# A change to a kernel

A Trainium2 kernel in raw Bass. Each change is traced through the code before it is run; then its result is given, and at the end why.

## The inputs

From the reference program:

~~~python
D_MODEL = 1024
BATCH = 1
SEQ = 256
DEPTH = 2
GRID_W = 64
CTX_LEN = 256
D_MIX = D_MODEL
HEAD_DIM = 64
ATT_W = D_MIX // 2
N_HEADS = ATT_W // HEAD_DIM
N_KV_HEADS = 2
GQA_GROUP = N_HEADS // N_KV_HEADS
KV_W = N_KV_HEADS * HEAD_DIM
CONV_W = D_MIX // 4
FOUR_W = D_MIX - ATT_W - CONV_W
FOUR_HEADS = 4
FOUR_HEAD_DIM = FOUR_W // FOUR_HEADS
CONV_K = 31
WINDOW = 128
BLOCK = 128
ROPE_BASE = 10000.0
EPS = 1e-6
NEG_INF = -1e30
SPLITS = (ATT_W, KV_W, KV_W, ATT_W, CONV_W, CONV_W, CONV_W, FOUR_W, FOUR_W)
IN_W = ATT_W + 2 * KV_W + ATT_W + 3 * CONV_W + 2 * FOUR_W
DEPTH_2 = 1
ROPE_THETA = 10000.0
RMS_EPS = 1e-6
Q_BLOCK = 128
A_HEADS = 8
A_KV_HEADS = 2
IDX_HEADS = 4
IDX_DIM = 64
TOPK_MAX = 256
B_PATTERNS = ((128, 1), (512, 4), (2048, 16))
B_N_GROUPS = 3
B_HEADS = 8
MEM_LEN = 256
M_HEADS = 4
M_HEAD_DIM = 128
BRANCH_WIDTH = 512
N_BRANCHES = 3
MOE_GROUPS = 4
EXPERTS_PER_GROUP = 4
N_EXPERTS = 16
MOE_TOPK = 2
EXPERT_HIDDEN = 512
IN_WIDTH = 6212
def setup_inputs(seed=0):
    out = dict(first_inputs(seed))
    for name, value in second_inputs(seed + 1).items():
        if name != "x":
            out[name + "_2"] = value
    return out
def setup_inputs(seed=0):
    import zlib
    import numpy as np
    out = dict(_drawn_inputs(seed))
    spreads = {}
    factors = {'attn_sink': 8.0,
     'conv_b': 3.333,
     'conv_ln_g': 4.75,
     'conv_ln_b': 3.989,
     'b_four': 4.503,
     'g_mem_2': 8.0,
     'b_gate_2': 2.725,
     'b_group_2': 29.84,
     'b_sub_2': 43.792,
     'g_final_2': 7.774,
     'g_ffn_2': 6.942}
    for name, (base, spread) in spreads.items():
        noise = np.random.default_rng([zlib.crc32(name.encode()), seed]).standard_normal(out[name].shape)
        drawn = base * np.exp(spread * noise) if base else spread * noise
        out[name] = jnp.asarray(drawn.astype(out[name].dtype))
    for name, factor in factors.items():
        out[name] = (out[name] * factor).astype(out[name].dtype)
    return out
~~~

## The kernel

This version passes the check below. Parts that the changes do not touch are left out, as marked.

~~~python
from contextlib import ExitStack
import numpy as np
import concourse.bass as bass
from concourse import mybir
ALU = mybir.AluOpType
ACT = mybir.ActivationFunctionType
AX = mybir.AxisListType
F32 = mybir.dt.float32
P = 128
D = 1024
KT = D // P
SEQ = 256
TT = SEQ // P
DEPTH = 2
HEADS, KVH, HD = 8, 2, 64
# ... lines 16 to 22 left out
CB, CA, KK, VV, QQ, FU, GA, GC, GF = 0, 2, 4, 5, 6, 10, 12, 16, 18
IN1 = 20
AQ, AK, IQ, IK, BQ, BK, AV, BV = 0, 4, 5, 7, 8, 20, 35, 36
MQ = (32, 33, 34, 48)
IN2 = 49
MK, MV = IN2, IN2 + 4
ROPED2 = list(range(32))
AT = {t: t for t in ROPED2} | {MQ[i]: 32 + i for i in range(4)} | {MK + i: (37, 39, 36, 38)[i] for i in range(4)}
ADA = 24
ROPED1 = [KK, QQ, QQ + 1, QQ + 2, QQ + 3]
FIRST1 = [CB, CB + 1, CA, CA + 1, *ROPED1, GF, VV, FU, FU + 1, GF + 1]
TILES1 = [t for t in FIRST1 if t not in (VV, FU, FU + 1)]
GATES = IN1 - len(FIRST1)
FIRST_PAIRED = (4 + FIRST1.index(KK)) // 2
# ... lines 37 to 54 left out
def fill_of(layer, what, x):
    n = ADA_BLOCKS + len(FILLS[0]) * layer + FILLS[layer].index((what, x))
    if layer:
        return n, n % 2, n - 1
    bank = 1 if what == "ada" or x == GATES - 1 else 0
    before = [fill_of(0, *f)[0] for f in FILLS[0][:n - ADA_BLOCKS] if (f[0] == "ada") == bank]
    return n, bank, before[-1] + 1 if before else ADA_BLOCKS - 1 + bank
NORM_ORDER = (((0, 1),), ((0,), (1,)))
PAIRED = ((KK, QQ), (QQ + 1, QQ + 2), (QQ + 3, GF))
# ... lines 64 to 76 stand in the diff
FIRST_V = (4 + 14 + 4 * 8 + 6 + 2 * (KT + 2) + IN1 + BV) // 2
PADDED = N_HEAD_BLOCKS + N_HEAD_BLOCKS % 2
UNIT = 2
SLOTS = 6
BASE = PADDED // UNIT
PAIR_UNITS = 12
PAIRS = N_EXP // 2
N_UNITS = BASE + PAIRS * PAIR_UNITS
# ... lines 85 to 113 left out
for _name, _w in [("cos", 256), ("sin", 256), ("dft0", 256), ("dft1", 256), ("bc", 128), ("bs", 128),
# ... lines 115 to 125 left out
def constants():
# ... lines 127 to 141 left out
    def rope(c, table, half, pos_of):
        d = i % 32
        freq = f(10000.0) ** (-np.arange(half, dtype=f) / f(half))
        ang = (pos_of[d // half][:, tok].astype(f) * freq[d % half][:, None]).astype(f)
        c[:, slice(*table["cos"])] = np.cos(ang)
        c[:, slice(*table["sin"])] = np.sin(ang) * np.where(i % HD < 32, -1, 1)[:, None]
# ... lines 148 to 170 left out
def build(nc, w_stream, ada_in, x_in, mem_in, cols_in, wfour_in, wsmall_in, c0_in, c1_in, c2_in, slots_in, mv_kept, mem_kept, slots, rows, out):
    ctx = ExitStack()
    with ctx:
        def sb(name, shape):
            return ctx.enter_context(nc.sbuf_tensor(name, shape, F32))
        def sem(name):
            return ctx.enter_context(nc.semaphore(name))
        ring = sb("ring", [P, SLOTS, UNIT, KT * P])
        X = sb("X", [P, 2, KT, SEQ])
        H = sb("H", [P, 2, KT, SEQ])
        PR = sb("PR", [P, 2 * IN1, SEQ])
        UN = sb("UN", [P, 4352])
        Y = sb("Y", [P, 16, SEQ])
        NB = sb("NB", [P, 2048])
        RS, RI, SA = (NB[:, n:n + 512] for n in (0, 512, 1024))
        RT = NB[:, 1536:2048].rearrange("p (b n) -> p b n", b=2)
# ... lines 187 to 196 left out
        SQ = sb("SQ", [P, 2, 512])
# ... lines 198 to 202 left out
        MORE = sb("MORE", [P, 2048])
# ... lines 204 to 240 left out
        E1 = PR.rearrange("p t n -> p (t n)")
# ... lines 242 to 253 left out
        YG = [Y.rearrange("p t n -> p (t n)")[:, q * D:(q + 1) * D] for q in range(4)]
# ... lines 255 to 262 left out
        T_IN = Y.rearrange("p t n -> p (t n)").rearrange("p (q k n) -> p q k n", q=4, k=4)
        T_IN = [T_IN[:, q, :, :] for q in range(4)]
        T_OUT = SP[:, 4 * 772:].rearrange("p (q k n) -> p q k n", q=3, k=4)
        T_OUT = [FT, *(T_OUT[:, q, :, :] for q in range(3))]
        V_T = [SP[:, 3072 * g:3072 * (g + 1)].rearrange("p (q k n) -> p q k n", q=3, k=4) for g in range(2)]
        V_T = [[x[:, q, :, :] for q in range(3)] for x in V_T]
        V_T.append([x.rearrange("p (k n) -> p k n", k=4) for x in (MORE[:, 0:1024], MORE[:, 1024:2048], X1[:, 1024:2048])])
        V_S = H[:, 1, :, :].rearrange("p k n -> p (k n)").rearrange("p (q k n) -> p q k n", q=4, k=4)
# ... lines 271 to 276 stand in the diff
        for whole, tiles in ((RO, (("logits", 20), ("place", 16), ("weight1", 16), ("weight2", 16), ("d", 5), ("e", 5), ("gap", 4),
                                   ("group", 4), ("is_top_g", 4), ("count_g", 4), ("top_g", 1), ("sum", 1))),
                             (UN[:, 4096:4352], (("is_top", 16), ("count", 16), ("first", 16), ("rest", 16), ("second", 16),
                                                 ("both", 16), ("top_1", 4), ("top_2", 4), ("w1", 1), ("w2", 1)))):
            n = 0
            for name, w in tiles:
                RF[name] = whole[:, n:n + TT * w].rearrange("p (t n) -> p t n", t=TT)
                n += TT * w
        lin = [ctx.enter_context(nc.psum_tensor(f"lin{i}", [P, 512], F32)) for i in range(2)]
        aux = [ctx.enter_context(nc.psum_tensor(f"aux{i}", [P, 512], F32)) for i in range(2)]
        sc = ctx.enter_context(nc.psum_tensor("sc", [P, 2, 1024], F32))
        Y1, X0, H1 = (x.rearrange("p k n -> p (k n)") for x in (Y, X[:, 0, :, :], H[:, 1, :, :]))
        ASIDE = {
            0: UN[:, 0:2048], 1: UN[:, 2048:4096], 2: SP[:, 0:2048], 3: SP[:, 2048:4096], 4: SP[:, 4096:6144],
            5: E1[:, 6144:8192], 6: E1[:, 8192:10240], 7: CW[:, 0:2048], 8: CW[:, 2048:4096], 9: MORE[:, 0:2048], 10: X1[:, 0:2048],
            11: Y1[:, 0:2048], 12: Y1[:, 2048:4096], 19: H1[:, 0:2048], 20: NB[:, 0:2048], 21: X0[:, 0:2048]}
        SPLIT = (SQ.rearrange("p b n -> p (b n)"), E1[:, 3584:4608])
        split_in = sem("split_in")
        aside_in = {n: sem(f"aside_in{n}") for n in ASIDE}
        ADA0 = [x.rearrange("p (k n) -> p k n", n=512) for x in (
            Y1[:, 0:2048], Y1[:, 2048:4096], *(E1[:, a:a + 2048] for a in range(0, 10240, 2048)), MORE[:, 0:2048])]
# ... lines 298 to 301 left out
        unit_in = [sem(f"unit_in{i}") for i in range(SLOTS)]
        unit_free = sem("unit_free")
        def place_of(n):
# ... lines 305 to 309 left out
            slot = (BASE + place - RING_AT) % SLOTS
            return ring[:, slot, :, :].rearrange("p b n -> p (b n)"), unit_in[slot], len(range(slot, BASE, SLOTS)) + n // PLACES + 1
# ... lines 312 to 318 left out
        aux_ready, aux_taken = sem("aux_ready"), sem("aux_taken")
        scores_ready, scores_taken = sem("scores_ready"), sem("scores_taken")
# ... lines 321 to 328 left out
        weights_mixed, tokens_mixed, half_in = (sem(n) for n in ("weights_mixed", "tokens_mixed", "half_in"))
        quarter_made, quarter_read, quarter_added = (sem(n) for n in ("quarter_made", "quarter_read", "quarter_added"))
# ... lines 331 to 358 left out
        def t1(name):
            return cb[:, slice(*C1[name])]
        def t2(name):
            return cb[:, slice(*C2[name])]
        def in_banks(n):
            return sc[:, n % 2, 0:SEQ], aux[n % 2][:, 0:SEQ], sc[:, (n + 1) % 2, 512:512 + SEQ]
        def out_banks(p):
            return lin[p % 2][:, 0:SEQ], sc[:, p % 2, 0:SEQ], sc[:, p % 2, 512:512 + SEQ]
        def out_at(p, product):
            x = p % 2
            return 14 * (p // 2) + {1: 1 + x, 5: 3 + x, 2: 5 + x, 6: 7 + x, 7: 9 + x, 3: 11 + x, 4: 13 + x}[product]
        def out_final(t):
# ... lines 371 to 376 stand in the diff
        def g_at(c, x, product):
            return G_PART + 14 * c + {1: 1, 2: 3, 6: 5, 5: 7, 7: 9, 3: 11, 4: 13}[product] + x
        def g_read(c, x, product):
            return G_READ + 10 * c + {1: 1, 6: 3, 5: 5, 7: 7, 4: 9}[product] + x
        def g_added(c, x, product):
            return G_ADDED + 6 * c + {2: 1, 5: 3, 3: 5}[product] + x
        def gate_unit(c, x):
            return FIRST_GATE + 2 * c + x + 3 * (c // 2)
# ... lines 385 to 387 left out
        def GT(t, b):
            n = 3 * t + b
            return H[:, 1, 2 + n, :] if n < 6 else Y[:, 6 + n, :] if n < EARLY else PR[:, n, :]
        def item(q, ks, mask, vs, bank, scale, sink=None, to=None, qs=None):
            return dict(qs=qs or [q], ks=ks, mask=mask, vs=vs, bank=bank, scale=scale, sink=sink, to=to,
                        w=sum(k.shape[-1] for k in ks))
        HALVES = [slice(0, HD), slice(HD, P)]
        def layer_items(layer):
            found = []
            for s in range(2 if layer == 0 else 1):
                for j in range(4):
                    for t in range(TT):
                        c = slice(t * P, (t + 1) * P)
                        for g, rows in enumerate(HALVES):
                            if s == 0:
                                ks, mask, chunks = [P1[rows, KK, :, :].rearrange("p s n -> p (s n)")], t1(f"band{t}"), range(4)
                            else:
                                ks, mask, chunks = [P1[rows, KK, 1, :]], t1("band0")[:, 256:512], (2, 3)
# ... lines 406 to 409 left out
        def branch_a():
            return [item(PR[rows, AT[AQ] + j, t * P:(t + 1) * P], [PR[rows, AT[AK], 0:P * (t + 1)]], MA[:, t, 0:P * (t + 1)],
                         [AVT[:, x, rows] for x in range(t + 1)], (rows, slice(0, P)), HD ** -0.5,
                         to=Y[:, j, t * P:(t + 1) * P])
# ... lines 414 to 416 left out
        def branch_b():
            return [item(None, [PR[rows, AT[BK] + 4 * g + j, t * P if g else 0:(t + 1) * P if g else SEQ] for g in range(3)],
                         t2(f"dil{t}"),
# ... lines 420 to 424 left out
        def branch_m():
            return [item(PR[:, AT[MQ[h]], t * P:(t + 1) * P], [PR[:, AT[MK + h], :]], t2("zero"),
                         [MVT[:, x, h * P:(h + 1) * P] for x in range(TT)], (slice(0, P), slice(t * P, (t + 1) * P)), P ** -0.5,
                         to=Y[:, 8 + h, :])
# ... lines 429 to 436 left out
        IDX_TURN = first["abm"]
# ... lines 438 to 449 left out
        block = ctx.enter_context(nc.Block())
        @block.tensor
        def _(pe):
# ... lines 453 to 462 left out
            def aux_bank(key=None):
                n = at["aux"]
                if n >= 2:
                    pe.wait_ge(aux_taken, n - 1)
# ... lines 467 to 488 left out
            def product(dst, rhs, wait_k=None, order=range(KT)):
# ... lines 490 to 497 left out
            def unit_of_pair():
                u = at["block"] // UNIT
                at["block"] += UNIT
                at["owed"], at["open"] = at["owed"] + at["open"], 0
                pe.wait_ge(unit_in[u % SLOTS], 16 * (u // SLOTS + 1))
                return ring[:, u % SLOTS, :, :]
            def quarter(dst, left, right, start=True):
                for i in range(4):
                    m = mm(dst, left[:, i * P:(i + 1) * P], right[:, i, :], start=start and i == 0, stop=i == 3, skip_group_check=True)
                    if i < 3:
                        frees(m)
                return m
            def paired_in(n):
                w, (s1, s2, s4) = unit_of_pair(), S_IN[n]
                lo, hi = LO_HI
                t1, t3, t2, t4 = T_IN
# ... lines 514 to 537 left out
            def paired_out(first_p):
                couple = (first_p, first_p + 1)
                hi, lo = LO_HI
                t1, t3, t2, t4 = T_OUT
# ... lines 542 to 785 left out
            for layer in range(DEPTH):
                L = f"l{layer}"
                ns = 2 if layer == 0 else 1
                for t in TILES1[4:] if layer == 0 else TILES1:
# ... lines 790 to 796 left out
                    if layer == 0 and t == GF:
                        pe.wait_ge(consts_in, 3 * 16)
                        for l in range(DEPTH):
                            if l == 0:
                                pe.wait_ge(quarter_added, 3 * (len(PAIRED) - 1))
                                mm(sc[:, l, 512:1024], t1("bc"), wfour[:, l, :, :], start=True, stop=True).then_inc(four_ready, 1)
                            mm(lin_bank(("four", l))[:, :], t1("bs"), wfour[:, l, :, :], start=True, stop=True).then_inc(lin_ready, 1)
                            if l == 1:
                                pe.wait_ge(quarter_added, 3 * len(PAIRED))
                                mm(sc[:, l, 512:1024], t1("bc"), wfour[:, l, :, :], start=True, stop=True).then_inc(four_ready, 1)
# ... lines 807 to 816 left out
                for s in range(ns):
                    bank = lin_bank((L, "dft", s))
                    for f in range(2):
                        for t in range(TT):
                            m = mm(bank[:, f * 256:(f + 1) * 256], FT[:, s * TT + t, f * P:(f + 1) * P], t1(f"dft{t}"), start=t == 0, stop=t == 1)
# ... lines 822 to 838 left out
                for t in range(2):
                    m = mm(bank[:, 0:n], t0("ones_c"), SQ[:, t, 0:n], start=t == 0, stop=t == 1)
# ... lines 841 to 853 left out
            HB = H[:, 0].rearrange("p k (i two) -> p two k i", two=TT)
            def sixteenth(dst, left, right, start=True):
                for i in range(4):
                    m = mm(dst, left[:, i, :], right[:, i, :], start=start and i == 0, stop=i == 3, skip_group_check=True)
                    if i < 3:
                        frees(m)
                return m
            def paired_values(g):
                lo, hi = (unit_of_weights() for _ in range(2))
                s1, s3, s2, s4 = (V_S[:, q, :, :] for q in range(4))
# ... lines 864 to 870 stand in the diff
                    pe.wait_ge(quarter_added, V_ADDED + 3 * (g - 1))
                sixteenth(alpha, HB[:, 0, 0:4, :], lo[:, :, 0:SEQ]).then_inc(quarter_made, 1)
                sixteenth(beta, HB[:, 0, 4:8, :], hi[:, :, 0:SEQ]).then_inc(quarter_made, 1)
                pe.wait_ge(quarter_read, V_READ + 5 * g + 1)
                pe.wait_ge(tokens_mixed, V_TOKENS + 4)
                pe.wait_ge(weights_mixed, V_WEIGHTS + 4 * g + 3)
                sixteenth(alpha, s2, t2, start=False).then_inc(quarter_made, 1)
                sixteenth(gamma, s1, t1).then_inc(quarter_made, 1)
                pe.wait_ge(quarter_read, V_READ + 5 * g + 2)
                sixteenth(alpha, s3, lo[:, :, SEQ:512], start=False).then_inc(quarter_made, 1)
                pe.wait_ge(quarter_read, V_READ + 5 * g + 3)
                sixteenth(gamma, s4, hi[:, :, SEQ:512], start=False).then_inc(quarter_made, 1)
                pe.wait_ge(quarter_read, V_READ + 5 * g + 4)
# ... lines 884 to 893 stand in the diff
                        (lambda k: pe.wait_ge(normed["mix"], k + 1)) if t == 0 else None).then_inc(lin_ready, 1)
                if t == AV + 13:
                    pe.wait_ge(quarter_read, V_READ + 5 * 3)
                    pe.wait_ge(quarter_added, V_ADDED + 3 * 3)
                    turn_tile(("in2", AV), turn["in2", AV], 0, TT)
                if t == BQ:
                    bank = aux_bank("iw")
                    pe.wait_ge(iw_in, 1)
# ... lines 902 to 904 left out
                if t == BQ + 2:
                    pe.wait_ge(roped, 5 * DEPTH + 8)
                    pe.wait_ge(key_doubled, 1)
                    for tt in range(TT):
                        s, w = IDX_TURN + tt, P * (tt + 1)
                        pe.wait_ge(scores_taken, s - 1)
                        for h in range(4):
                            r = slice(h % 2 * HD, h % 2 * HD + HD)
                            a = h % 2 * 512 + h // 2 * w
                            m = mm(sc[:, s % 2, a:a + w], PR[r, AT[IQ] + h // 2, tt * P:(tt + 1) * P],
                                   PR[r, AT[IK], 0:w], start=True, stop=True, skip_group_check=True)
                        m.then_inc(scores_ready, 1)
            pe.wait_ge(roped, 5 * DEPTH + len(ROPED2))
            pe.wait_ge(mv_in, 16)
            pe.wait_ge(aux_taken, turn["turn", ("in2", AV)] + 1)
            pe.wait_ge(idx_mask, 1)
            def paired_gates(c):
                lo, hi = LO_HI
                h11, h12 = H[:, 0, 0:4, 0:P], H[:, 0, 0:4, P:SEQ]
                h21, h22 = H[:, 0, 4:8, 0:P], H[:, 0, 4:8, P:SEQ]
                t1, t3, t2, t4 = (G_T[:, q, :, :] for q in range(4))
                w = {}
                for x in range(2):
                    assert at["block"] // UNIT == gate_unit(c, x)
                    w[x] = unit_of_pair()
                    if c == 0 and x == 0:
                        pe.wait_ge(scores_taken, scored_first["abm"] + len(STAGES["abm"]))
                        pe.wait_ge(fill_taken, GATES_FROM + EARLY)
                        pe.wait_ge(lin_taken, at["lin"])
                    if c:
                        pe.wait_ge(quarter_added, g_added(c - 1, x, 3))
                    if c >= 2:
                        pe.wait_ge(quarter_read, g_read(c - 2, x, 4))
                    quarter(g_banks(c, x)[0], w[x][:, 0, lo], h11).then_inc(quarter_made, 1)
                for x in range(2):
                    quarter(g_banks(c, x)[1], w[x][:, 0, hi], h21).then_inc(quarter_made, 1)
                for x in range(2):
                    pe.wait_ge(quarter_read, g_read(c, x, 1))
                    pe.wait_ge(tokens_mixed, G_TOKENS + 3)
                    pe.wait_ge(weights_mixed, G_WEIGHTS + 8 * c + 3 * (x + 1))
                    quarter(g_banks(c, x)[0], G_S[x][1], t2, start=False).then_inc(quarter_made, 1)
                for x in range(2):
                    if c:
                        pe.wait_ge(quarter_read, g_read(c - 1, x, 4))
                    quarter(g_banks(c, x)[2], G_S[x][0], t1).then_inc(quarter_made, 1)
                for x in range(2):
                    pe.wait_ge(quarter_read, g_read(c, x, 6))
                    quarter(g_banks(c, x)[0], w[x][:, 1, lo], t3, start=False).then_inc(quarter_made, 1)
                for x in range(2):
                    pe.wait_ge(quarter_read, g_read(c, x, 5))
                    pe.wait_ge(weights_mixed, G_WEIGHTS + 8 * c + 7 + x)
                    quarter(g_banks(c, x)[2], G_S[x][2], h22, start=False).then_inc(quarter_made, 1)
                for x in range(2):
                    pe.wait_ge(quarter_read, g_read(c, x, 7))
                    pe.wait_ge(tokens_mixed, G_TOKENS + 4)
                    quarter(g_banks(c, x)[0], w[x][:, 1, hi], t4, start=False).then_inc(quarter_made, 1)
                at["owed"] += 2
            def early_gate(i):
                if i in GATE_STEPS:
                    n = GATES_FROM + GATE_STEPS.index(i)
                    pe.wait_ge(fill_taken, n - 1)
                    product(sc[:, n % 2, 512:512 + SEQ], lambda k: H[:, 0, k, :]).then_inc(fill_ready, 1)
# ... lines 967 to 1210 left out
        def _(act):
# ... lines 1212 to 1219 left out
            def half_turned(bank):
                n = ropes[0]
                ropes[0] += 1
                if n >= 2:
                    act.wait_ge(roped, n - 1)
                for q in range(4):
                    r = q ^ 1
                    to = RT[32 * q:32 * q + 32, n % 2, :]
                    if len(bank.shape) == 3:
                        ins = fn(to.rearrange("p (two i) -> p two i", two=TT), bank[32 * r:32 * r + 32, :, :], ACT.Copy)
                    else:
                        ins = fn(to, bank[32 * r:32 * r + 32, 0:SEQ], ACT.Copy)
                return ins
# ... lines 1233 to 1254 left out
            def attention(name, between):
# ... lines 1256 to 1258 left out
                for p in range(n_pairs + lag + 1):
                    between(2 * p)
                    for x in range(2):
# ... lines 1262 to 1269 left out
                        if p < n_pairs:
                            it, g = items[2 * p + x], first[name] + 2 * p + x
                            act.wait_ge(bias_ready, g + 1)
                            lo = 1
                            if it["sink"] is not None:
                                sinks += 1
                                act.wait_ge(sink_in, sinks)
                                lo = 0
# ... lines 1278 to 1357 left out
            for layer in range(DEPTH):
# ... lines 1359 to 1373 left out
                for t in TILES1[2:] if layer == 1 else TILES1:
# ... lines 1375 to 1392 left out
                    if layer == 0 and t == GF:
                        for l in range(DEPTH):
                            act.wait_ge(four_ready, l + 1)
                            fn(WF[:, l, 0, :, :].rearrange("p f n -> p (f n)"), sc[:, l, 512:1024], ACT.Copy).then_inc(four_taken, 1)
                            fn(WF[:, l, 1, :, :].rearrange("p f n -> p (f n)"), take()[:, :], ACT.Copy).then_inc(lin_taken, 1)
                    if layer == 0 and t in (CA, CA + 1):
                        act.wait_ge(open_ready, t - CA + 1)
                        fn(P1[:, t, 0:2, :], sc[:, t - CA, 0:512], ACT.Copy).then_inc(open_taken, 1)
# ... lines 1401 to 1438 left out
            for k in range(KT):
                act.wait_ge(aux_taken, turn["l1", "out", k] + 1)
                if k >= 2:
                    act.wait_ge(sq_added, (KT - 1) * at["sq"] + max(1, k - 2))
                elif k == 0:
                    act.wait_ge(sq_added, (KT - 1) * at["sq"])
                fn(SQ[:, k % 2, 0:SEQ], X[:, 0, k, :], ACT.Square, scale=GG[:, 1, k:k + 1])
                fn(SQ[:, k % 2, SEQ:512], X[:, 0, k, :], ACT.Square).then_inc(sq_ready, 1)
# ... lines 1447 to 1451 left out
            for t in range(IN2):
                if t == AV:
                    fn(SQ[:, 0, 0:SEQ], take()[:, 0:SEQ], ACT.Copy).then_inc(lin_taken, 1)
                elif BV <= t < BV + 12:
                    if t % 4 == 0:
# ... lines 1457 to 1459 left out
                        act.wait_ge(quarter_made, V_PART + 7 * g + 1)
                        fn(BVT[:, 0, f0], alpha, ACT.Copy).then_inc(quarter_read, 1)
                        act.wait_ge(quarter_made, V_PART + 7 * g + 3)
                        fn(BVT[:, 0, f1], alpha, ACT.Copy).then_inc(quarter_read, 1)
                        act.wait_ge(quarter_made, V_PART + 7 * g + 4)
                        if g >= 2:
                            act.wait_ge(quarter_added, V_ADDED + 3 * (g - 2) + 2)
                        fn(V_Z[:, g % 2, :], gamma, ACT.Copy).then_inc(quarter_read, 1)
                        act.wait_ge(quarter_made, V_PART + 7 * g + 5)
# ... lines 1469 to 1474 stand in the diff
                        bank, to = by_parity(bank), to.rearrange("p (two i) -> p two i", two=TT)
                    ins = fn(to[0:HD] if t == IK else to, bank[0:HD] if t == IK else bank, ACT.Copy)
                    if t == IK:
                        fn(IWT, bank[HD:HD + 4], ACT.Copy).then_inc(iw_in, 1)
                    if t in ROPED2:
                        ins = half_turned(bank)
                    ins.then_inc(lin_taken, 1)
                    if t == BQ:
                        act.wait_ge(roped, 5 * DEPTH + IK + 1)
                        fn(PR[HD:P, AT[IK], :], PR[0:HD, AT[IK], :], ACT.Copy).then_inc(key_doubled, 1)
            def early_gate(i):
                if i in GATE_STEPS:
                    n = GATES_FROM + GATE_STEPS.index(i)
                    act.wait_ge(fill_ready, n + 1)
                    fn(GT(*divmod(n - GATES_FROM, 3)), sc[:, n % 2, 512:512 + SEQ], ACT.Copy).then_inc(fill_taken, 1)
# ... lines 1490 to 1494 left out
            for c, pairs in enumerate(GATES_LATE):
# ... lines 1496 to 1505 left out
                for x in range(2):
                    act.wait_ge(quarter_made, g_at(c, x, 5))
                    if c:
                        act.wait_ge(quarter_added, g_added(c - 1, x, 5))
# ... lines 1510 to 1519 left out
                for x in range(2):
                    act.wait_ge(quarter_added, g_added(c, x, 3))
# ... lines 1522 to 1525 left out
            for k in range(KT):
                act.wait_ge(aux_taken, turn["out2", k] + 1)
                if k >= 2:
                    act.wait_ge(sq_added, (KT - 1) * at["sq"] + max(1, k - 2))
                fn(SQ[:, k % 2, 0:SEQ], X[:, 0, k, :], ACT.Square).then_inc(sq_ready, 1)
# ... lines 1531 to 1533 left out
            fn(RV[:, 0, :], sc[:, 1, 0:TT], ACT.Sqrt, bias=col("eps")).then_inc(ffn_root, 1)
            warm_up(ACT.Exp)
            act.wait_ge(ffn_scale, 1)
            for tt in range(TT):
                act.wait_ge(tk_ready, tt + 1)
                fn(TK[:, tt, :], sc[:, tt, :], ACT.Copy, scale=RV[:, 1, tt:tt + 1]).then_inc(tk_in, 1)
# ... lines 1540 to 1553 left out
            def experts(i, last=False):
# ... lines 1555 to 1559 left out
                fn(HT.rearrange("p k n -> p (k n)"), aux[0][:, :], ACT.Copy).then_inc(e_hid_in, 1)
# ... lines 1561 to 1585 left out
        def _(pool):
# ... lines 1587 to 1607 left out
            for name in ("l0", "l1"):
# ... lines 1609 to 1613 left out
                if name == "l0":
                    for n in range(4):
                        if n == 2:
                            pool.wait_ge(tokens_mixed, 8)
# ... lines 1618 to 1644 left out
        def _(dve):
# ... lines 1646 to 1659 left out
            def add_squares(ks, ns, total=SA):
                for k in ks:
# ... lines 1662 to 1668 left out
                    v.tensor_tensor(total[:, c], total[:, c] if k > 1 else SQ[:, 0, c], SQ[:, k % 2, c], ALU.add).then_inc(sq_added, 1)
# ... lines 1670 to 1684 left out
            def modulation(chunk):
# ... lines 1686 to 1690 left out
                ins.then_inc(aux_taken, 1)
                dve.wait_ge(aux_taken, at["aux"])
            def modulation_of(b):
# ... lines 1694 to 1698 left out
                v.tensor_tensor(MOD[:, 0, shift, :], bank[:, 0:2, :], wide("b_ada0", 2 * b), ALU.add)
                v.tensor_tensor(MOD[:, 0, scale, :], bank[:, 2:4, :], wide("b_ada0", KT + 2 * b), ALU.add).then_inc(aux_taken, 1)
                dve.wait_ge(aux_taken, at["aux"])
                v.scalar_tensor_tensor(out=GS[:, 2 * b:2 * b + 2, :], in0=MOD[:, 0, scale, :], scalar=1.0,
                                       in1=wide("norm_g0", 2 * b), op0=ALU.add, op1=ALU.mult).then_inc(mod_ready, 1)
                dve.wait_ge(mod_ready, b + 1)
            def gains(layer):
                for s in range(2):
# ... lines 1707 to 1716 stand in the diff
                rt, y = RT[0:x.shape[0], b, :], x
                if halves:
                    rt, y = (z.rearrange("p (two i) -> p two i", two=TT) for z in (rt, x))
                    cos, sin = by_parity(cos), by_parity(sin)
                step(v.tensor_tensor(rt, rt, sin, ALU.mult))
                n = step(v.tensor_tensor(y, y, cos, ALU.mult))
                after(n)
                v.tensor_tensor(x, x, RT[0:x.shape[0], b, :], ALU.add).then_inc(roped, 1)
            def attention(name, between=lambda i: None):
                items, lag = STAGES[name], LAG[name]
                n_pairs = len(items) // 2
                def scaled(p):
# ... lines 1729 to 1733 left out
                    for x, g in enumerate((g0, g0 + 1)):
# ... lines 1735 to 1738 left out
                def read(p):
                    for i in (2 * p, 2 * p + 1):
# ... lines 1741 to 1746 left out
                        most = SK[:, it["sink"]:it["sink"] + 1] if it["sink"] is not None else -3e38
                        v.tensor_tensor_reduce(out=buf[:, 1:1 + w], in0=sc[:, s % 2, 0:w], in1=it["mask"], scale=1.0,
                                               scalar=most, op0=ALU.add, op1=ALU.max, accum_out=st[:, 0:1]).then_inc(scores_taken, 1)
                        dve.wait_ge(scores_taken, s + 1)
                        v.tensor_scalar(st[:, 1:2], st[:, 0:1], -it["scale"], None, ALU.mult).then_inc(bias_ready, 1)
                for p in range(n_pairs + lag + 2):
# ... lines 1753 to 1756 left out
                    for q in valued(name, p - 1, n_pairs, lag):
                        it = items[2 * q]
                        v.tensor_copy(it["to"], take()[:, 0:it["to"].shape[-1]]).then_inc(aux_taken, 1)
# ... lines 1760 to 1766 left out
            for layer in range(DEPTH):
# ... lines 1768 to 1770 left out
                if layer == 0:
# ... lines 1772 to 1800 left out
                    v.tensor_tensor(T_IN[0], H[:, 1, 0:4, :], H[:, 0, 0:4, :], ALU.subtract).then_inc(tokens_mixed, 1)
                    dve.wait_ge(tokens_mixed, 1)
                    v.tensor_tensor(T_IN[1], H[:, 1, 4:8, :], H[:, 1, 0:4, :], ALU.subtract).then_inc(tokens_mixed, 1)
                    v.tensor_tensor(T_IN[2], H[:, 1, 4:8, :], T_IN[0], ALU.subtract).then_inc(tokens_mixed, 1)
                    dve.wait_ge(tokens_mixed, 3)
# ... lines 1806 to 1870 left out
                for t in range(2):
# ... lines 1872 to 1876 left out
                    v.tensor_tensor(y[:, :, SEQ - 1:NYQ:-1], y[:, :, 1:NYQ], odd, ALU.subtract).then_inc(four_odd, 1)
                    dve.wait_ge(four_odd, 2 * layer + t + 1)
                    v.tensor_tensor(y[:, :, 1:NYQ], y[:, :, 1:NYQ], odd, ALU.add).then_inc(aux_taken, 1)
# ... lines 1880 to 1885 left out
                def between(p):
# ... lines 1887 to 1893 left out
                    if layer == 0 and p == n_pairs + 2:
                        dve.wait_ge(gated, 4)
                        v.tensor_tensor(T_OUT[0], YB[:, 4:8, 1, :], YB[:, 4:8, 0, :], ALU.subtract).then_inc(tokens_mixed, 1)
# ... lines 1897 to 1904 left out
                dve.wait_ge(aux_taken, at["aux"])
                for n_gate in range(4, KT):
                    gate_by(n_gate)
                if layer == 0:
                    dve.wait_ge(gated, KT)
                    dve.wait_ge(tokens_mixed, 5)
                    v.tensor_tensor(T_OUT[2], YB[:, 0:4, 1, :], T_OUT[0], ALU.subtract).then_inc(tokens_mixed, 1)
                    v.tensor_tensor(T_OUT[1], YB[:, 0:4, 1, :], YB[:, 4:8, 1, :], ALU.subtract).then_inc(tokens_mixed, 1)
                    dve.wait_ge(tokens_mixed, 6)
                    v.tensor_tensor(T_OUT[3], YB[:, 0:4, 0, :], T_OUT[2], ALU.subtract).then_inc(tokens_mixed, 1)
                    def joined(p, product, bank, s, t, before=None):
                        dve.wait_ge(quarter_made, OUT_PART + out_at(p, product))
                        if before:
                            dve.wait_ge(quarter_read, OUT_READ + out_at(p, before))
# ... lines 1919 to 1944 left out
                    dve.wait_ge(quarter_read, OUT_READ + out_at(3, 4))
                else:
                    for t in range(KT):
                        bank = take((L, "out", t))
                        v.scalar_tensor_tensor(out=X[:, 0, t, :], in0=bank[:, 0:SEQ], scalar=MOD[:, layer, 2 * KT + t, 0:1],
                                               in1=X[:, 0, t, :], op0=ALU.mult, op1=ALU.add).then_inc(aux_taken, 1)
                        add_squares([t - 1], 2)
                    add_squares([KT - 1], 2)
            dve.wait_ge(aux_taken, at["aux"])
            for name, c, dst, gain in (("mix", slice(0, SEQ), H[:, 0], GG[:, 2, :]),
                                       ("fin1", slice(SEQ, 512), X[:, 0], col("final_g", 0, KT))):
                dve.wait_ge(lin_taken, turn[name] + 1)
                after(step(v.reciprocal(RI[:, c], RS[:, c])))
                for k in range(KT):
# ... lines 1959 to 1973 stand in the diff
                            dve.wait_ge(unit_in[u % SLOTS], 16 * (u // SLOTS + 1))
                        t1, t2, t4 = V_T[g]
                        v.tensor_tensor(t1, lo[:, :, SEQ:512], lo[:, :, 0:SEQ], ALU.subtract).then_inc(weights_mixed, 1)
                        dve.wait_ge(weights_mixed, V_WEIGHTS + 4 * g + 1)
                        v.tensor_tensor(t2, hi[:, :, SEQ:512], t1, ALU.subtract).then_inc(weights_mixed, 1)
                        v.tensor_tensor(lo[:, :, SEQ:512], hi[:, :, SEQ:512], lo[:, :, SEQ:512], ALU.subtract).then_inc(weights_mixed, 1)
                        dve.wait_ge(weights_mixed, V_WEIGHTS + 4 * g + 3)
                        v.tensor_tensor(t4, hi[:, :, 0:SEQ], t2, ALU.subtract).then_inc(weights_mixed, 1)
                    HB = H[:, 0].rearrange("p k (i two) -> p two k i", two=TT)
                    a11, a12, a21, a22 = (HB[:, tt, k:k + 4, :] for tt in range(TT) for k in (0, 4))
                    s1, s3, s2, s4 = (V_S[:, q, :, :] for q in range(4))
                    dve.wait_ge(keys_taken, 2 * DEPTH)
                    dve.wait_ge(normed["mix"], KT)
                    v.tensor_tensor(s1, a21, a22, ALU.add).then_inc(tokens_mixed, 1)
                    v.tensor_tensor(s3, a11, a21, ALU.subtract).then_inc(tokens_mixed, 1)
                    dve.wait_ge(tokens_mixed, V_TOKENS + 2)
                    v.tensor_tensor(s2, s1, a11, ALU.subtract).then_inc(tokens_mixed, 1)
                    dve.wait_ge(tokens_mixed, V_TOKENS + 3)
                    v.tensor_tensor(s4, a12, s2, ALU.subtract).then_inc(tokens_mixed, 1)
                if t == BV:
                    mixed_values(0)
                if BV <= t < BV + 12 and t % 4 == 0:
# ... lines 1996 to 1998 left out
                    dve.wait_ge(quarter_made, V_PART + 7 * g + 2)
                    dve.wait_ge(quarter_read, V_READ + 5 * g + 1)
                    v.tensor_tensor(BVT[:, 0, f0], BVT[:, 0, f0], beta, ALU.add).then_inc(quarter_added, 1)
                    if g < 2:
                        mixed_values(g + 1)
                    dve.wait_ge(quarter_read, V_READ + 5 * g + 4)
                    v.tensor_tensor(BVT[:, 1, f1], BVT[:, 1, f1], V_Z[:, g % 2, :], ALU.add).then_inc(quarter_added, 1)
                    dve.wait_ge(quarter_made, V_PART + 7 * g + 6)
                    v.tensor_tensor(BVT[:, 0, f1], BVT[:, 0, f1], gamma, ALU.add).then_inc(quarter_added, 1)
                    if g == 1:
                        g1, g3, g2, g4 = (G_T[:, q, :, :] for q in range(4))
                        h11, h12, h21, h22 = (H[:, 0, k:k + 4, a:a + P] for k in (0, 4) for a in (0, P))
                        v.tensor_tensor(g1, h12, h11, ALU.subtract).then_inc(tokens_mixed, 1)
                        v.tensor_tensor(g3, h22, h12, ALU.subtract).then_inc(tokens_mixed, 1)
                        dve.wait_ge(tokens_mixed, G_TOKENS + 1)
                        v.tensor_tensor(g2, h22, g1, ALU.subtract).then_inc(tokens_mixed, 1)
                        dve.wait_ge(tokens_mixed, G_TOKENS + 3)
                        v.tensor_tensor(g4, h21, g2, ALU.subtract).then_inc(tokens_mixed, 1)
                if t == BQ - 1:
                    v.tensor_copy(IW[:, :, 0:4], take("iw")[:, 0:8].rearrange("p (t n) -> p t n", t=TT)).then_inc(aux_taken, 1)
                    dve.wait_ge(aux_taken, at["aux"])
                if t == BQ + 1:
                    rounds = []
                    for tt in range(TT):
# ... lines 2023 to 2029 left out
                        ins.then_inc(scores_taken, 1)
                        dve.wait_ge(scores_taken, s + 1)
# ... lines 2032 to 2050 left out
            def mixed_gate(c, x, step):
                u, (lo, hi) = gate_unit(c, x), LO_HI
                w, (s1, s2, s4) = ring[:, u % SLOTS, :, :], G_S[x]
                if step == 0:
                    dve.wait_ge(unit_in[u % SLOTS], 16 * (u // SLOTS + 1))
                    if c:
                        dve.wait_ge(quarter_made, g_at(c - 1, x, 5))
                    v.tensor_tensor(s1, w[:, 1, lo], w[:, 1, hi], ALU.add).then_inc(weights_mixed, 1)
                elif step == 1:
                    v.tensor_tensor(w[:, 1, lo], w[:, 0, lo], w[:, 1, lo], ALU.subtract).then_inc(weights_mixed, 1)
                else:
                    dve.wait_ge(weights_mixed, G_WEIGHTS + 8 * c + 3 * x + 1)
# ... lines 2063 to 2076 left out
            def joined_gates(c, then):
                pairs = GATES_LATE[c]
                for x in range(2):
                    to = halves_of(pairs[x][0])[0]
# ... lines 2081 to 2083 left out
                for x in range(2):
                    to = halves_of(pairs[x][1])[1]
# ... lines 2086 to 2090 left out
                for x in range(2):
                    to = halves_of(pairs[x][0])[1]
# ... lines 2093 to 2312 left out
def kernel(**inputs):
# ... lines 2314 to 2317 left out
    halves = np.concatenate([np.arange(16) + n for n in (0, 32, 16, 48)])
    turned = np.concatenate([halves + HD * h for h in range(HEADS)])
# ... lines 2320 to 2369 left out
    for name, key in (("g_mix", "g_mix_2"), ("g_mem", "g_mem_2"), ("g_ffn", "g_ffn_2"), ("b_gate", "b_gate_2")):
# ... lines 2371 to 2407 left out
~~~

## The check

Each version is built for the chip and then run in the instruction-level simulator with its race detector on. The run must end, and the outputs must be finite and agree with the reference within bounds. A version can fail by a data race, a semaphore race, a deadlock, NaN or inf, wrong values, a read of memory that it has not written, or a refusal by the build. The simulator fills memory that was never written with NaN and refuses most reads of bytes that still belong to an earlier tile.

## Change 1, to the kernel above

~~~diff
--- before.py
+++ after.py
@@ -64,13 +64,17 @@
 QUARTER = 4 * P
 LO_HI = (slice(0, QUARTER), slice(QUARTER, 2 * QUARTER))
 FINAL = (0, 2, 1, 3, 4, 6, 5, 7)
-OUT_PART, V_PART = 7 * 3, 7 * 7
-OUT_READ, V_READ = 5 * 3, 5 * 3 + 7 * 4
-V_ADDED, V_WEIGHTS, V_TOKENS = 3 * 3, 4 * 7, 4 * 2
+OUT_PART, B_PART = 7 * 3, 7 * 7
+OUT_READ, B_READ = 5 * 3, 5 * 3 + 7 * 4
+B_ADDED, B_WEIGHTS, V_TOKENS = 3 * 3, 4 * 7, 4 * 2
+COUPLES = (BQ + 8, BK + 2, BK + 8)
+V_PART, V_READ = B_PART + 14 * len(COUPLES), B_READ + 10 * len(COUPLES)
+V_ADDED, V_WEIGHTS = B_ADDED + 6 * len(COUPLES), B_WEIGHTS + 8 * len(COUPLES)
 G_PART, G_READ, G_ADDED = V_PART + 7 * 3, V_READ + 5 * 3, V_ADDED + 3 * 3
 G_WEIGHTS, G_TOKENS = V_WEIGHTS + 4 * 3, V_TOKENS + 4
 GATES_LATE = (((8, 9), (10, 11)), ((12, 13), (14, 15)), ((16, 17), (18, 19)), ((20, 21), (22, 23)))
 MIX_ORDER = (6, 7, 4, 5, 0, 1, 2, 3)
+FIRST_IN2 = (4 + 14 + 4 * 8 + 6 + 2 * (KT + 2) + IN1) // 2
 N_HEAD_BLOCKS = DEPTH * (ADA + IN1 + KT) - 4 * ADA_BLOCKS + IN2 + 8 + ADA + 12 + KT
 FIRST_OUT = (4 + len(FIRST1) + sum(n if what == "gate" else 4 * n for what, _, _, n in SEQUENCE if what == "ada") + GATES) // 2
 FIRST_GATE = (4 + 14 + 4 * 8 + 6 + 2 * (KT + 2) + IN1 + IN2 + EARLY + 1) // 2
@@ -271,6 +275,11 @@
         G_S = [MORE[:, 512 * q:512 * (q + 1)] for q in range(4)] + [X1[:, 1024:1536], X1[:, 1536:2048]]
         G_S = [G_S[0:3], G_S[3:6]]
         G_T = NB.rearrange("p (q k n) -> p q k n", q=4, k=4)
+        Y_ALL = Y.rearrange("p t n -> p (t n)")
+        B_T = [[Y_ALL[:, 512 * (3 * x + q):512 * (3 * x + q + 1)] for q in range(3)] for x in range(2)]
+        B_T = [B_T, [[MORE[:, 512 * q:512 * (q + 1)] for q in range(3)],
+                     [MORE[:, 1536:2048], *(Y_ALL[:, a:a + 512] for a in (3072, 3584))]]]
+        B_Z = SQ[:, 0, 0:SEQ].rearrange("p (x n) -> p x n", x=2)
         G_Z = SQ[:, 0, 0:SEQ].rearrange("p (x n) -> p x n", x=2)
         V_Z = SQ[:, 1, :].rearrange("p (b n) -> p b n", b=2)
         RF = {}
@@ -371,6 +380,17 @@
             return out_at(t // 2, 4 if t % 2 else 3)
         def v_banks(g):
             return sc[:, g % 2, 0:SEQ], sc[:, g % 2, 512:512 + SEQ], aux[g % 2][:, 0:SEQ]
+        def b_banks(c, x):
+            a, b = 512 * (c % 2), 512 * ((c + 1) % 2)
+            return sc[:, x, a:a + P], aux[x][:, 0:P], sc[:, x, b:b + P]
+        def b_at(c, x, product):
+            return B_PART + 14 * c + {1: 1, 2: 3, 6: 5, 5: 7, 7: 9, 3: 11, 4: 13}[product] + x
+        def b_read(c, x, product):
+            return B_READ + 10 * c + {1: 1, 6: 3, 5: 5, 7: 7, 4: 9}[product] + x
+        def b_added(c, x, product):
+            return B_ADDED + 6 * c + {2: 1, 5: 3, 3: 5}[product] + x
+        def b_tiles(c, x):
+            return [[PR[:, AT[COUPLES[c] + 2 * x + f], tt * P:(tt + 1) * P] for tt in range(TT)] for f in range(2)]
         def g_banks(c, x):
             a, b = 512 * (c % 2), 512 * ((c + 1) % 2)
             return sc[:, x, a:a + P], lin[x][:, 0:P], sc[:, x, b:b + P]
@@ -864,7 +884,8 @@
                 t1, t2, t4 = V_T[g]
                 alpha, beta, gamma = v_banks(g)
                 if g < 2:
-                    pe.wait_ge(scores_taken, IDX_TURN + TT)
+                    pe.wait_ge(quarter_read, V_READ)
+                    pe.wait_ge(quarter_added, V_ADDED)
                     pe.wait_ge(aux_taken, at["aux"])
                 else:
                     pe.wait_ge(quarter_read, V_READ + 5 * (g - 1))
@@ -884,10 +905,49 @@
                 pe.wait_ge(weights_mixed, V_WEIGHTS + 4 * g + 4)
                 sixteenth(alpha, HB[:, 1, 4:8, :], t4, start=False).then_inc(quarter_made, 1)
                 at["owed"] += 2
+            def paired_queries(c):
+                lo, hi = LO_HI
+                s1, s3, s2, s4 = (V_S[:, q, :, :] for q in range(4))
+                w = {}
+                for x in range(2):
+                    assert at["block"] // UNIT == FIRST_IN2 + COUPLES[c] // 2 + x
+                    w[x] = unit_of_pair()
+                    if c == 0 and x == 0:
+                        pe.wait_ge(scores_taken, IDX_TURN + TT)
+                        pe.wait_ge(aux_taken, at["aux"])
+                    if c:
+                        pe.wait_ge(quarter_added, b_added(c - 1, x, 3))
+                    quarter(b_banks(c, x)[0], w[x][:, 0, lo], HB[:, 0, 0:4, :]).then_inc(quarter_made, 1)
+                for x in range(2):
+                    quarter(b_banks(c, x)[1], w[x][:, 0, hi], HB[:, 0, 4:8, :]).then_inc(quarter_made, 1)
+                for x in range(2):
+                    pe.wait_ge(quarter_read, b_read(c, x, 1))
+                    pe.wait_ge(tokens_mixed, V_TOKENS + 4)
+                    pe.wait_ge(weights_mixed, B_WEIGHTS + 8 * c + 4 * x + 3)
+                    quarter(b_banks(c, x)[0], B_T[c % 2][x][1], s2, start=False).then_inc(quarter_made, 1)
+                for x in range(2):
+                    if c:
+                        pe.wait_ge(quarter_read, b_read(c - 1, x, 4))
+                    quarter(b_banks(c, x)[2], B_T[c % 2][x][0], s1).then_inc(quarter_made, 1)
+                for x in range(2):
+                    pe.wait_ge(quarter_read, b_read(c, x, 6))
+                    quarter(b_banks(c, x)[0], w[x][:, 1, lo], s3, start=False).then_inc(quarter_made, 1)
+                for x in range(2):
+                    pe.wait_ge(quarter_read, b_read(c, x, 5))
+                    quarter(b_banks(c, x)[2], w[x][:, 1, hi], s4, start=False).then_inc(quarter_made, 1)
+                for x in range(2):
+                    pe.wait_ge(quarter_read, b_read(c, x, 7))
+                    pe.wait_ge(weights_mixed, B_WEIGHTS + 8 * c + 4 * x + 4)
+                    quarter(b_banks(c, x)[0], B_T[c % 2][x][2], HB[:, 1, 4:8, :], start=False).then_inc(quarter_made, 1)
+                at["owed"] += 2
             for t in range(IN2):
                 if BV <= t < BV + 12:
                     if (t - BV) % 4 == 0:
                         paired_values((t - BV) // 4)
+                    continue
+                if t in COUPLES:
+                    paired_queries(COUPLES.index(t))
+                if any(a <= t < a + 4 for a in COUPLES):
                     continue
                 bank = lin_bank(("in2", t))
                 product(bank[:, 0:SEQ], lambda k: H[:, 0, k, :],
@@ -1469,6 +1529,33 @@
                         fn(BVT[:, 1, f1], alpha, ACT.Copy).then_inc(quarter_read, 1)
                         act.wait_ge(quarter_made, V_PART + 7 * g + 7)
                         fn(BVT[:, 1, f0], alpha, ACT.Copy).then_inc(quarter_read, 1)
+                elif t in COUPLES:
+                    c = COUPLES.index(t)
+                    for x in range(2):
+                        act.wait_ge(quarter_made, b_at(c, x, 1))
+                        fn(b_tiles(c, x)[0][0], b_banks(c, x)[0], ACT.Copy).then_inc(quarter_read, 1)
+                    for x in range(2):
+                        act.wait_ge(quarter_made, b_at(c, x, 6))
+                        fn(b_tiles(c, x)[1][0], b_banks(c, x)[0], ACT.Copy).then_inc(quarter_read, 1)
+                    for x in range(2):
+                        act.wait_ge(quarter_made, b_at(c, x, 5))
+                        if c:
+                            act.wait_ge(quarter_added, b_added(c - 1, x, 5))
+                        fn(B_Z[:, x, :], b_banks(c, x)[2], ACT.Copy).then_inc(quarter_read, 1)
+                    for x in range(2):
+                        act.wait_ge(quarter_made, b_at(c, x, 7))
+                        fn(b_tiles(c, x)[1][1], b_banks(c, x)[0], ACT.Copy).then_inc(quarter_read, 1)
+                    for x in range(2):
+                        act.wait_ge(quarter_made, b_at(c, x, 4))
+                        fn(b_tiles(c, x)[0][1], b_banks(c, x)[0], ACT.Copy).then_inc(quarter_read, 1)
+                    for x in range(2):
+                        act.wait_ge(quarter_added, b_added(c, x, 3))
+                        half_turned(PR[:, AT[t + 2 * x + 1], :]).then_inc(half_in, 1)
+                    for x in range(2):
+                        act.wait_ge(quarter_read, b_read(c, x, 4))
+                        half_turned(PR[:, AT[t + 2 * x], :]).then_inc(half_in, 1)
+                elif any(a < t < a + 4 for a in COUPLES):
+                    continue
                 else:
                     bank, to = take()[:, 0:SEQ], PR[:, AT[t], :]
                     if BQ <= t < BK + 12:
@@ -1707,10 +1794,12 @@
                     v.scalar_tensor_tensor(out=GS[:, :, s], in0=MOD[:, layer, KT:2 * KT, s], scalar=1.0,
                                            in1=col(f"norm_g{layer}", 0, KT), op0=ALU.add, op1=ALU.mult).then_inc(gains_ready, 1)
             ropes = [0]
-            def rope(key, x, cos, sin, halves=False):
+            def rope(key, x, cos, sin, halves=False, turned=None):
                 b = ropes[0] % 2
                 ropes[0] += 1
-                if key is None:
+                if turned is not None:
+                    dve.wait_ge(half_in, turned)
+                elif key is None:
                     dve.wait_ge(half_in, ropes[0])
                 else:
                     dve.wait_ge(lin_taken, turn[key] + 1)
@@ -1959,15 +2048,52 @@
                     v.scalar_tensor_tensor(out=dst[:, k, :], in0=X[:, 0, k, :], scalar=gain[:, k:k + 1], in1=RI[:, c],
                                            op0=ALU.mult, op1=ALU.mult).then_inc(normed[name], 1)
             dve.wait_ge(normed["fin1"], KT)
+            def mixed_queries(c, x):
+                u, (lo, hi), (t1, t2, t4) = FIRST_IN2 + COUPLES[c] // 2 + x, LO_HI, B_T[c % 2][x]
+                w, n = ring[:, u % SLOTS, :, :], B_WEIGHTS + 8 * c + 4 * x
+                dve.wait_ge(unit_in[u % SLOTS], 16 * (u // SLOTS + 1))
+                v.tensor_tensor(t1, w[:, 1, lo], w[:, 0, lo], ALU.subtract).then_inc(weights_mixed, 1)
+                v.tensor_tensor(w[:, 1, lo], w[:, 1, hi], w[:, 1, lo], ALU.subtract).then_inc(weights_mixed, 1)
+                dve.wait_ge(weights_mixed, n + 1)
+                v.tensor_tensor(t2, w[:, 1, hi], t1, ALU.subtract).then_inc(weights_mixed, 1)
+                dve.wait_ge(weights_mixed, n + 3)
+                v.tensor_tensor(t4, w[:, 0, hi], t2, ALU.subtract).then_inc(weights_mixed, 1)
             for t in range(IN2):
-                if t in ROPED2:
+                if t == COUPLES[0] - 2:
+                    mixed_queries(0, 0)
+                    mixed_queries(0, 1)
+                if t in COUPLES:
+                    c = COUPLES.index(t)
+                    for x in range(2):
+                        to = b_tiles(c, x)[0][0]
+                        dve.wait_ge(quarter_made, b_at(c, x, 2))
+                        dve.wait_ge(quarter_read, b_read(c, x, 1))
+                        v.tensor_tensor(to, to, b_banks(c, x)[1], ALU.add).then_inc(quarter_added, 1)
+                    if c + 1 < len(COUPLES):
+                        mixed_queries(c + 1, 0)
+                    for x in range(2):
+                        to = b_tiles(c, x)[1][1]
+                        dve.wait_ge(quarter_read, b_read(c, x, 7))
+                        v.tensor_tensor(to, to, B_Z[:, x, :], ALU.add).then_inc(quarter_added, 1)
+                    for x in range(2):
+                        to = b_tiles(c, x)[1][0]
+                        dve.wait_ge(quarter_made, b_at(c, x, 3))
+                        dve.wait_ge(quarter_read, b_read(c, x, 6))
+                        v.tensor_tensor(to, to, b_banks(c, x)[2], ALU.add).then_inc(quarter_added, 1)
+                    for n, tile in enumerate((t + 1, t + 3, t, t + 2)):
+                        rope(None, PR[:, AT[tile], :], t2("cos"), t2("sin"), True, turned=2 * len(PAIRED) + 4 * c + n + 1)
+                        if n == 1 and c + 1 < len(COUPLES):
+                            mixed_queries(c + 1, 1)
+                elif any(a < t < a + 4 for a in COUPLES):
+                    pass
+                elif t in ROPED2:
                     if t == 0:
                         dve.wait_ge(c2_in_s, 16)
                     rows = HD if t == IK else P
                     rope(("in2", t), PR[0:rows, AT[t], :], t2("cos")[0:rows], t2("sin")[0:rows], BQ <= t)
                 elif t == AV + 13:
                     v.tensor_copy(AVT[:, :, :], take(("turn", ("in2", AV)))[:, 0:SEQ].rearrange("p (t n) -> p t n", t=TT)).then_inc(aux_taken, 1)
-                if t == BK:
+                if t == IQ:
                     def mixed_values(g):
                         lo, hi = (ring[:, u % SLOTS, :, :].rearrange("p b (k n) -> p (b k) n", n=512) for u in (FIRST_V + 2 * g, FIRST_V + 2 * g + 1))
                         for u in (FIRST_V + 2 * g, FIRST_V + 2 * g + 1):
~~~

### Trace

1. The diff in order.
   - Constants: `B_PART`=49, `B_READ`=43, `B_ADDED`=9, `B_WEIGHTS`=28. `COUPLES`=(16,22,28). `V_PART`=91, `V_READ`=73, `V_ADDED`=27, `V_WEIGHTS`=52, `FIRST_IN2`.
   - Views: `B_T` on Y and MORE, `B_Z` on SQ.
   - `b_banks` on four `sc` banks and both `aux`, plus counters and `b_tiles`.
   - `paired_values`: the wait for g<2.
   - PE: `paired_queries`, with tiles 16-19, 22-25 and 28-31 skipped.
   - ACT: copies, then `half_turned` with `half_in`.
   - DVE: `rope(turned=)`, `mixed_queries`, the additions, and the token sums moved from t=20 to t=5.

2. Units. FIRST_IN2=(4+14+32+6+20+20)/2=48. FIRST_V=(96+36)/2=66, which is 48+18. The couples use units 56,57, then 59,60, then 62,63. Tiles 20,21 take unit 58 and tiles 26,27 unit 61. With each pair advancing `at["block"]` by 2, the assert holds.

3. Counters on PE. Products issue in the order 1,1,2,2,6,6,5,5,7,7,3,3,4,4, so offsets 1,3,5,7,9,11,13 plus x match `b_at`. ACT issues 1,6,5,7,4 in pairs, which is `b_read`. DVE adds 2,5,3 in pairs, which is `b_added`. Ends: 49+42=91, 43+30=73, 9+18=27, 28+24=52, equal to the V constants, so the gate constants move along with them.

4. Is the algebra right? With b11=w[0,lo], b12=w[1,lo], b21=w[0,hi], b22=w[1,hi], DVE forms t1=b12-b11, b22-b12 in place, t2=b22-t1 and t4=b21-t2. These are the four differences that `mixed_values` forms. PE multiplies them by s1, s3, s2 and a22, and multiplies b22 by s4. Destinations: product 1 plus 2 to (f0,tt0); the running alpha plus gamma to (f1,tt0); alpha after 7 plus Z to (f1,tt1); alpha after 4 to (f0,tt1). This matches the BVT places.

5. Does the in-place write of `w[:, 1, lo]` race with the t1 read just before it? Both are VectorE instructions with no wait between them. The DRAIN section of the Trainium skill's VectorE page says that a next op that is not held starts before the pipe empties, and warns only that a read after a write is unsafe. Here the later one writes what the earlier one read. The reads of t1 and t2 that follow have waits n+1 and n+3. PE reads `w[x][:, 1, lo]` for product 7 only after waiting n+3, and n+2 is that write.

6. Banks. At c=0, x=0: alpha is `sc[:,0,0:128]`, beta `aux[0]`, gamma `sc[:,0,512:640]`. At c=1 alpha and gamma swap. Alpha at c=1 waits `b_added(0,x,3)`, after DVE's last gamma and beta reads; gamma at c=1 waits `b_read(0,x,4)`, ACT's last alpha read. At c=2 alpha takes the gamma bank of c=1, covered by `b_added(1,x,3)`. Within a couple, each later alpha product waits for the read of the previous one, and product 3 waits for read 5. The PSUM page's bank rule is met.

7. Entry and exit. c=0 waits `scores_taken` ≥ IDX_TURN+TT and all `aux` turns. DVE produces these at t=BQ+1=9, before t=16, and "iw" is taken at t=7. Exit: `paired_values` for g<2 waits V_READ=73 and V_ADDED=27, so every couple bank has been read.

8. ACT tiles. `B_Z` at c=1 waits `b_added(0,x,5)`. At t=35 ACT writes the same SQ bytes for AV; before that it waited `b_added(2,x,3)`, which follows DVE's Z reads. The f1 tiles are turned after `b_added(c,x,3)`, the f0 tiles after `b_read(c,x,4)`; product 2's addition is earlier in the DVE order. Both halves are therefore complete.

9. Layout. HB's tokens are (two i), so tt0 holds the even tokens and tt1 the odd. `half_turned` gets a two-dimensional PR view and copies it flat; `rope(..., True)` views it as (two i) with `by_parity` cos and sin. The orders agree.

10. Slots of RT. ACT turns t+1, t+3, t, t+2 and DVE ropes in the same order, so both n%2 sequences match. The third turn waits for the first rope, which needs only the first turn. No cycle arises there.

11. Does `turned=2 * len(PAIRED) + 4 * c + n + 1` hit the right count? It assumes 6 earlier increments of `half_in`. PAIRED has three pairs, yet GF is not in ROPED1, so only 5 ropes run in layer 0. If just five increments occurred, the wait for tile 18 would need 10 with 9 made; ACT would stop at tile 21, because its slot needs that rope: a deadlock. If GF's copy also increments, the base is 6. The paired ACT lines of layer 0 are left out. The old `rope(None)` waits on `half_in` ≥ `ropes[0]`, at most 5, so it fits both. This stays open.

12. Loading. At t=14 DVE waits for units 56 and 57; the latter reuses the slot of unit 51 (tiles 6,7), finished by then. During c=0 it waits for units 59 and 60, whose slots held units 53 and 54 (tiles 10 to 13), already done. `at["owed"] += 2` per couple is the form `paired_gates` uses for two units.

13. Scratch. `B_T[0]` is Y[0:3072]; c=2 rewrites it while c=1 runs, after `b_read(1,1,1)`, so PE's c=0 products are finished. `B_T[1]` uses MORE and Y[3072:4096]. `V_T[2]` overwrites MORE only at g=1, behind later PE products. Y's branch outputs and the late G_S come afterwards. Lines of the top-k rounds are left out, so their scratch cannot be checked.

14. Moved sums. V_S in H[:,1] is now written at t=5, after `keys_taken` ≥ 4 and `normed["mix"]` ≥ 8. It was written at t=20 under the same waits, so earlier readers remain ordered. The `tokens_mixed` count runs 9 to 12 as before, ahead of G's 13 to 16. `mixed_values` is still defined before BV.

15. Weighing. All visible counts, banks and layouts close. The riskiest new access is the alpha bank reuse across couples, closed by `pe.wait_ge(quarter_added, b_added(c - 1, x, 3))`. The residual doubt is the base 6 of `half_in`, which would give a deadlock if wrong; nothing printed contradicts it. The forecast is a pass.

Verdict before the run: it passes the check (chance of passing: 69 in 100).

### Result

The version deadlocked.

~~~text
DeadlockException: Deadlock detected!
simulate(): machine quiescent with 24 timeline(s) still parked — deadlock:
  core 0 I-1968: parked on SemWait { wait: SyncWait { sync_type: semaphore, id: 185, ant_name: Some("quarter_read"), wait_mode: sem_ge_imm, wait_value: Some(54), wait_reg: None }, receive_overhead_ns: 12 }
  core 0 I-5534: parked on SemWait { wait: SyncWait { sync_type: semaphore, id: 174, ant_name: Some("roped"), wait_mode: sem_ge_imm, wait_value: Some(30), wait_reg: None }, receive_overhead_ns: 8 }
  core 0 I-6326: parked on SemWait { wait: SyncWait { sync_type: semaphore, id: 213, ant_name: Some("rows_in"), wait_mode: sem_ge_imm, wait_value: Some(1), wait_reg: None }, receive_overhead_ns: 8 }
  core 0 I-7834: parked on SemWait { wait: SyncWait { sync_type: semaphore, id: 183, ant_name: Some("half_in"), wait_mode: sem_ge_imm, wait_value: Some(10), wait_reg: None }, receive_overhead_ns: 7 }
[cut]
~~~

## Trying a fix

Step 11 found it: only the five `ROPED1` tiles raise `half_in` before the couples. VectorE's wait for 10 (I-7834, tile 18) meets 9, so `roped` stays at 29 below I-5534's 30 for tile 21. The base must be 5; this is its only printed use.

~~~diff
--- before.py
+++ after.py
@@ -2082,5 +2082,5 @@
                         v.tensor_tensor(to, to, b_banks(c, x)[2], ALU.add).then_inc(quarter_added, 1)
                     for n, tile in enumerate((t + 1, t + 3, t, t + 2)):
-                        rope(None, PR[:, AT[tile], :], t2("cos"), t2("sin"), True, turned=2 * len(PAIRED) + 4 * c + n + 1)
+                        rope(None, PR[:, AT[tile], :], t2("cos"), t2("sin"), True, turned=len(ROPED1) + 4 * c + n + 1)
                         if n == 1 and c + 1 < len(COUPLES):
                             mixed_queries(c + 1, 1)
~~~

The waits become 6 to 9, 10 to 13 and 14 to 17, each the increment of its own turned tile. Rope 30 then follows and tile 21 can be turned. No wait is left short, since each still covers the write of its RT half. The remaining risk is that the old stop hid later faults: couples 1 and 2, their ring units, and scratch in left-out lines have not yet run to the end. Chance of passing: 77 in 100.

The patched version passed the check.

The pass bears out a base of 5 and shows no second fault in this check; it was not run on a chip. The patch cures the fault: each wait asks for its own turn, and no order, overlap or part of the change is given up. The count of five follows from the stop: VectorE passed its wait for 9 and stayed at 10 after the four turns of couple 0. That the five are the `ROPED1` tiles is inferred, since the ACT lines of layer 0 are left out. No other printed wait uses this base.

## Why change 1 failed

The code decides it: a `half_in` wait must ask only for increments that ACT can make without that rope. Before the change these tiles waited on `lin_taken` at their own turn, which ACT raised after each half turn. The unkeyed `rope` used the running `ropes[0]`. A chip would hang too (not run): the Trainium skill's page on debugging hangs lists unsatisfiable semaphore waits as a cause.

The trace in hindsight. Step 11 reached the exact failure but left the base open on the idea that "If GF's copy also increments, the base is 6". Step 15 went on to say "nothing printed contradicts it", which overlooks the printed signs against 6.

The printed code favours 5. `ROPED1 = [KK, QQ, QQ + 1, QQ + 2, QQ + 3]` omits `GF`. The unkeyed `rope` waits for `half_in` at `ropes[0]`, one increment per rope. Later waits count `5 * DEPTH` ropes. A turn of GF by `half_turned` would also advance `ropes[0]` on ACT alone and break the shared RT slots. `2 * len(PAIRED)` counts tiles in pairs, GF included, and not turns. The pass of the patched version agrees with 5.

Step 10 is also wrong in one clause: the first rope "needs only the first turn". With base 6 it waits for 7, the second turn, and the fourth rope waits for the first turn of the next couple, since the turn of tile 20 raises `lin_taken` and not `half_in`. Its "No cycle arises there" did not apply the new wait values.

To carry over. When a change replaces a running semaphore count with a computed base, count the increments from the list whose members make them, then check that no wait needs an increment that can be made only after the work behind that wait.
